# A change to a kernel

A Trainium2 kernel in raw Bass. Each change is traced through the code before it is run; then its result is given, and at the end why.

## The inputs

From the reference program:

~~~python
D_MODEL = 1024
BATCH = 1
SEQ = 512
DEPTH = 1
CTX_LEN = 256
GRID_W = 64
HY_WIDTH = 512
HY_BANDS = 16
HY_EMB = 2 * HY_BANDS + 1
HY_FILTER_ORDER = 64
HY_DECAY_TARGET = 1e-2
HY_DECAY_SHORT = 0.3
HY_DECAY_LONG = 1.5
RW_HEADS = 8
RW_HEAD = 64
RW_WIDTH = RW_HEADS * RW_HEAD
LORA_W = 64
LORA_A = 64
LORA_G = 128
RW_LN_EPS = 64e-5
SCAN_DIRECTIONS = (False, True)
HY_COLS = 3 * HY_WIDTH
RW_COLS = 3 * RW_WIDTH + LORA_W + LORA_A + LORA_G
GATE_COLS = 2 * D_MODEL
IN_COLS = HY_COLS + RW_COLS + GATE_COLS
RW_SPLITS = (RW_WIDTH, 2 * RW_WIDTH, 3 * RW_WIDTH, 3 * RW_WIDTH + LORA_W, 3 * RW_WIDTH + LORA_W + LORA_A)
STATE_LO = RW_WIDTH
STATE_HI = 3 * RW_WIDTH + LORA_W + LORA_A
N_EXPERTS = 16
D_EXPERT = 2048
EC_CAPACITY = 2
NORM_EPS = 1e-6
DEPTH_2 = 2
CHUNK = 64
N_MIXERS = 2
N_HEADS = 16
HEAD_DIM = D_MODEL // N_HEADS
IDX_HEADS = 8
IDX_DIM = 64
TOPK_MAX = 256
Q_BLOCK = 128
ROPE_THETA = 10000.0
SSM_GROUP = 16
N_GROUPS = D_MODEL // SSM_GROUP
SSM_STATE = 64
def setup_inputs(seed=0):
    out = dict(first_inputs(seed))
    for name, value in second_inputs(seed + 1).items():
        if name != "x":
            out[name + "_2"] = value
    return out
def setup_inputs(seed=0):
    import zlib
    import numpy as np
    out = dict(_drawn_inputs(seed))
    spreads = {}
    factors = {'hy_ffn_b1': 3.422,
     'hy_freq': 3.239,
     'rw_ln_b': 3.473,
     'norm_mix_2': 8.0,
     'norm_ffn_2': 6.951,
     'attn_q_gain_2': 8.0,
     'attn_k_gain_2': 8.0,
     'ssm_a_re_2': 64.0,
     'ssm_a_im_2': 39.192,
     'ssm_log_dt_2': 47.376,
     'ssm_b_re_2': 51.28,
     'ssm_b_im_2': 53.08,
     'ssm_c_re_2': 51.896,
     'ssm_c_im_2': 56.672,
     'ffn_conv_b_2': 7.473}
    for name, (base, spread) in spreads.items():
        noise = np.random.default_rng([zlib.crc32(name.encode()), seed]).standard_normal(out[name].shape)
        drawn = base * np.exp(spread * noise) if base else spread * noise
        out[name] = jnp.asarray(drawn.astype(out[name].dtype))
    for name, factor in factors.items():
        out[name] = (out[name] * factor).astype(out[name].dtype)
    return out
~~~

## The kernel

This version passes the check below. Parts that the changes do not touch are left out, as marked.

~~~python
import math
from contextlib import ExitStack, contextmanager
import numpy as np
import concourse.bass as bass
import concourse.mybir as mybir
F32 = mybir.dt.float32
I32 = mybir.dt.int32
ALU = mybir.AluOpType
ACT = mybir.ActivationFunctionType
AX = mybir.AxisListType
P = 128
D = 1024
DT = D // P
L = 512
LT = L // P
CTX = 256
CTT = CTX // P
# ... lines 18 to 45 left out
SLOTS = 3
SLOT_W = 4096
SSM_P = 64
SSM_C = 16
GROUPS = D // SSM_C
ST = GROUPS // 2
STEP = 8
STEP_PLACES = 2
# ... lines 54 to 64 left out
def stage(nc, *names):
    sems = [nc.alloc_semaphore(nc_name(nc, n)) for n in names]
    with nc.Block(no_gpsimd_drain=True) as block:
        yield (block, *sems)
    nc.clear_and_free_semaphores(sems)
    nc.all_engine_barrier()
# ... lines 71 to 82 left out
        self.eng.wait_ge(self.sem, self.n)
class WeightRing:
    def __init__(self, nc, ctx, chunks):
        self.buf = ctx.enter_context(sbuf(nc, "weight_ring", [P, SLOTS, SLOT_W], F32))
        first = next(n for n, c in enumerate(chunks) if c[0][0].tensor.name.startswith("in_exp_w"))
        self.lent = {SLOTS + i: (first + SLOTS, first + end) for i, end in enumerate(LENT_UNTIL)}
# ... lines 89 to 94 stand in the diff
        self.used = nc.alloc_semaphore("weights_used")
        self.chunks, self.issued, self.taken, self.parts = chunks, 0, 0, [0] * n_slots
        self.level, self.gates, self.slot, self.previous = {}, {}, [], []
        last = [-1] * n_slots
        for n in range(len(chunks)):
            usable = [i for i in range(n_slots) if i < SLOTS or self.lent[i][0] <= n < self.lent[i][1]]
            slot = min(usable, key=lambda i: last[i])
            self.slot.append(slot)
            self.previous.append(last[slot])
            last[slot] = n
# ... lines 105 to 110 stand in the diff
    def load_ahead(self, sync, taken_here):
        while self.issued < len(self.chunks):
            n = self.issued
            if self.previous[n] >= self.taken + taken_here or self.places[self.slot[n]] is None:
                break
            if self.previous[n] >= 0:
                sync.wait_ge(self.used, self.previous[n] + 1)
            if n in self.gates:
                sync.wait_ge(*self.gates[n])
            slot = self.slot[n]
            off = 0
            for src, shape in self.chunks[n]:
                width = int(np.prod(shape[1:]))
                dst = self.places[slot][0:shape[0], off:off + width]
                if len(shape) == 3:
                    dst = dst.rearrange("p (a b) -> p a b", a=shape[1])
                sync.dma_start(dst, src).then_inc(self.landed[slot], 16)
                self.parts[slot] += 1
                off += width
            self.level[n] = 16 * self.parts[slot]
            self.issued += 1
    def chunk(self, n):
        return self.places[self.slot[self.taken + n]]
# ... lines 134 to 138 left out
def shape_constants():
# ... lines 140 to 157 left out
    half = np.stack([h == e, h > e, h < e, h >= e, h <= e, pair, pair_t] + levels + levels_t, axis=1)
# ... lines 159 to 186 left out
    return {
        "k_square": f(square), "k_half": f(half), "k_dft": f(np.stack([cos, sin])),
# ... lines 189 to 201 left out
FRONT_MODS, LATE_MODS = 4, 8
def weight_chunks(I, s5_dram, s5_taps):
    w_in = I["w_in"][0]
    out = []
    out += [[rows(I["mod_w"][0], 0, 8, 512 * j, 512)] for j in range(FRONT_MODS)]
    out += [[rows(w_in, 0, 8, HY_COLS + 512 * j, min(512, RW_COLS - 512 * j))] for j in range(4)]
    out += [[rows(I["mod_w"][0], 0, 8, 512 * j, 512)] for j in range(FRONT_MODS, FRONT_MODS + LATE_MODS)]
# ... lines 209 to 213 left out
    for j in range(4):
        out += [[rows(w_in, 0, 8, GATE0 + 256 * j, 256), rows(w_in, 0, 8, GATE0 + D + 256 * j, 256)]]
        out += [[rows(I["hy_proj"][0], 0, 4, 256 * j, 256), rows(I["rw_proj"][0], 0, 4, 256 * j, 256)]]
    out += [[rows(I["w_out"][0], 4 * j, 4, 0, D)] for j in range(2)]
# ... lines 218 to 228 left out
    out += [[rows(I["attn_w_out_2"][0], 4 * j, 4, 0, D)] for j in range(2)]
    for i in range(2):
# ... lines 231 to 235 left out
        out += [[rows(I["ffn_w_down_2"][i], 4 * j, min(4, FF_T - 4 * j), 0, D)] for _ in range(2) for j in range(6)]
# ... lines 237 to 248 left out
class Core:
    def __init__(self, nc, ctx, I):
        def sb(name, shape, dt=F32):
            return ctx.enter_context(sbuf(nc, name, shape, dt))
        self.nc, self.I = nc, I
        self.square = sb("square", [P, N_SQ, P])
        self.half = sb("half_square", [P, N_HALF, 64])
        self.misc = sb("misc", [P, 16])
        self.cols = sb("cols", [P, COL_TILES * P])
        self.mod = sb("mod", [P, 48, 2])
        self.mod2 = sb("mod2", [P, 2, 48])
        self.x, self.hT = sb("x", [P, LT, D]), sb("h_T", [P, DT, L])
# ... lines 261 to 266 stand in the diff
        self.gain_cols, self.gain_tiles = sb("gain_cols", [P, 48]), sb("gain_tiles", [48, P])
        self.ps = ctx.enter_context(nc.psum_tensor("banks", [P, 8, 512], F32))
        self.result_stored = nc.alloc_semaphore("result_stored")
        self.s5_dram = nc.dram_tensor("s5_matrices", (4, 2, P, SLOT_W), F32, kind="Internal").ap()
        self.s5_taps = nc.dram_tensor("s5_steps", (P, ST, 2, P), F32, kind="Internal").ap()
        self.s5_tap_rows = nc.dram_tensor("s5_tap_rows", (P, 8, P), F32, kind="Internal").ap()
        self.rows_moved, self.s5_const_landed = nc.alloc_semaphore("rows_moved"), nc.alloc_semaphore("s5_const_landed")
        self.s5_blanked, self.s5_stored = nc.alloc_semaphore("s5_blanked"), nc.alloc_semaphore("s5_stored")
        self.ring = WeightRing(nc, ctx, weight_chunks(I, self.s5_dram, self.s5_taps))
        first = next(n for n, c in enumerate(self.ring.chunks) if c[0][0].tensor.name == "s5_matrices")
        self.ring.gates[first] = (self.s5_stored, 16 * 64)
# ... lines 278 to 280 left out
        return self.cols[:, COL[name] + j:COL[name] + j + n]
def load_constants(k):
    nc, I = k.nc, k.I
    with sbuf(nc, "param_rows", [P, COL_TILES, P], F32) as prow, \
            stage(nc, "consts_landed", "rows_cleared", "rows_landed", "turned", "columns") as \
            (block, consts_landed, rows_cleared, rows_landed, turned, columns):
# ... lines 287 to 297 stand in the diff
            act.wait_ge(rows_cleared, 1)
            for name, n in PARAMS:
                a = I[name]
                letters = " ".join("abcd"[:len(a.shape)])
                src = a.rearrange(f"{letters} -> ({letters})").rearrange("(r c) -> r c", c=P)
                r = 0
                while r < n:
                    at = COL[name] + r
                    m = min(n - r, P - at % P)
                    act.dma_start(prow[at % P:at % P + m, at // P, :], src[r:r + m, :]).then_inc(rows_landed, 16)
                    n_loads[0] += 1
# ... lines 309 to 315 stand in the diff
        @block.vector
        def _(dve):
            dve.memset(prow[:], 0.0).then_inc(rows_cleared, 1)
            dve.wait_ge(turned, COL_TILES)
            for t in range(COL_TILES):
                dve.tensor_copy(k.cols[:, t * P:t * P + P], k.ps[:, t // 4, (t % 4) * P:(t % 4) * P + P]).then_inc(columns, 1)
def silu_columns(k):
    with stage(k.nc, "cleared", "silu_done") as (block, cleared, silu_done):
        @block.sync
        def _(sync):
            k.ring.load_ahead(sync, 0)
# ... lines 327 to 340 left out
def modulation_columns(pe, k, part, bank, col0, n):
    for m in range(4):
        mm = pe.matmul(k.ps[:, bank, col0 + n * m:col0 + n * m + n], part[:, m * P:m * P + P], k.misc[:, 7:7 + n],
                       start=True, stop=True)
    return mm
class Spread:
    def __init__(self, nc, ctx, row_of):
        sb = lambda name, shape: ctx.enter_context(sbuf(nc, name, shape, F32))
        self.rows, self.row_of = 4 * len(row_of), row_of
        self.part = sb("mod_parts", [P, 2, 512])
        self.tiles = sb("mod_tiles", [self.rows, 4, P])
    def products(self, pe, k, chunk, bank):
        return modulation_product(pe, k, chunk, bank)
    def spread(self, queue, j, buf):
        row = self.row_of[j]
        return [queue.dma_start(self.tiles[4 * j:4 * j + 4, q, :],
                                self.part[32 * q + row:32 * q + row + 1, buf, :].rearrange("q (m c) -> q m c", m=4))
                for q in range(4)]
    def finish(self, k, outs):
        with stage(k.nc, "turned", "added") as (block, turned, added):
            @block.sync
            def _(sync):
                k.ring.load_ahead(sync, 0)
            @block.tensor
            def _(pe):
                for q in range(4):
                    mm = pe.matmul(k.ps[:, 0, 0:self.rows], self.tiles[:, q, :], k.sq("eye")[0:self.rows, 0:self.rows],
# ... lines 368 to 370 left out
            def _(dve):
                dve.wait_ge(turned, 1)
                row = 0
                for out, bias in outs:
                    n = bias.shape[1]
                    dve.tensor_tensor(out, k.ps[:, 0, row:row + n], bias, ALU.add).then_inc(added, 1)
                    row += n
def front(k, t, context, hT):
# ... lines 379 to 396 stand in the diff
        @block.tensor
        def _(pe):
            def turn_columns(j):
                pe.wait_ge(copied, j + 1)
                modulation_columns(pe, k, part[:, j, :], 4, 8 * j, 2).then_inc(columns, 1)
            for j in range(n_chunks):
                k.ring.wait(pe, j)
                modulation_product(pe, k, j, j).then_inc(products, 1)
# ... lines 405 to 411 stand in the diff
                    pe.wait_ge(factors, 1)
                if j >= 4:
                    pe.wait_ge(evac_a, j - 3)
                    pe.wait_ge(evac_v, j - 3)
                for u in range(tiles):
                    to = k.ps[:, a, u * P:u * P + P] if u < LT else k.ps[:, b, (u - LT) * P:(u - LT) * P + P]
                    mm = pe.transpose(to, target(u)[:, j * P:j * P + P], k.sq("eye"))
                mm.then_inc(turned, 1)
        @block.scalar
        def _(act):
            def copy(j):
# ... lines 423 to 438 stand in the diff
                c = j % 2
                to = hT[:, j, L:TOK] if c else hT[:, j, 0:L]
                act.activation(to, k.ps[:, pairs[j % 4][c], 0:CTX if c else L], ACT.Identity,
                               bias=k.mod[:, j:j + 1, c], scale=t[:, 8 * c + j:8 * c + j + 1]).then_inc(evac_a, 1)
        @block.vector
        def _(dve):
            link = Chain(dve, linked)
            link(dve.tensor_copy(t[:, 24:38], k.col("rw_mu", 0, 14)))
            link(dve.tensor_copy(t[:, 52:66], k.col("rw_mu", 14, 14)))
# ... lines 448 to 456 stand in the diff
                                   spread(k.col("mod_b", 0, 16), 2), ALU.add))
            link(dve.scalar_tensor_tensor(out=t[:, 0:8], in0=k.mod[:, 8:16, 0], scalar=1.0,
                                          in1=k.col("norm1_pre", 0, 8), op0=ALU.add, op1=ALU.mult))
            dve.scalar_tensor_tensor(out=t[:, 8:16], in0=k.mod[:, 8:16, 1], scalar=1.0,
                                     in1=k.col("norm1_pre", 0, 8), op0=ALU.add, op1=ALU.mult).then_inc(factors, 1)
            dve.wait_ge(factors, 1)
            for j in range(DT):
# ... lines 464 to 466 left out
                dve.tensor_scalar(to, k.ps[:, pairs[j % 4][c], 0:CTX if c else L], t[:, 8 * c + j:8 * c + j + 1],
                                  k.mod[:, j:j + 1, c], ALU.mult, ALU.add).then_inc(evac_v, 1)
    k.ring.done(n_chunks)
# ... lines 470 to 475 left out
def project_with_shifts(k, hT, tiles, taps, bias, dst, dst_ctx, ctx_tiles, n_chunks, source_read=None):
    nc = k.nc
    with stage(nc, "products", "middle", "sums", "sums_linked") as (block, products, middle, sums, linked):
        @block.sync
        def _(sync):
            k.ring.load_ahead(sync, n_chunks)
# ... lines 482 to 484 left out
        def _(pe):
            for i in range(tiles):
# ... lines 487 to 489 left out
                width = 4 if i // 4 < tiles // 4 else tiles % 4
# ... lines 491 to 500 left out
                mm.then_inc(products, 1)
        @block.scalar
        def _(act):
            for i in range(tiles):
                b = 2 * (i % 4)
                act.wait_ge(products, i + 1)
                if i % 4 == 3 or i == tiles - 1:
                    act.sem_inc(k.ring.used, 1)
                ins = act.activation(dst(i), k.ps[:, b, :], ACT.Identity, scale=taps[:, tiles + i:tiles + i + 1],
                                     bias=bias[:, i:i + 1] if bias is not None else 0.0)
                if i in ctx_tiles:
                    ins = act.activation(dst_ctx(i), k.ps[:, b + 1, 0:CTX], ACT.Identity,
                                         scale=taps[:, tiles + i:tiles + i + 1],
                                         bias=bias[:, i:i + 1] if bias is not None else 0.0)
                ins.then_inc(middle, 1)
        @block.vector
        def _(dve):
            link = Chain(dve, linked)
            for i in range(tiles):
                b = 2 * (i % 4)
                dve.wait_ge(middle, i + 1)
                before, after = taps[:, i:i + 1], taps[:, 2 * tiles + i:2 * tiles + i + 1]
# ... lines 523 to 526 left out
    k.ring.done(n_chunks)
def wrapped_sine(dve, act, link, arg, out, tmp):
    link(dve.tensor_scalar(tmp, arg, 1.0 / TWO_PI, ROUND, ALU.mult, ALU.add))
    link(dve.tensor_scalar(tmp, tmp, ROUND, None, ALU.subtract))
    for part in (PI2_A, PI2_B, PI2_C):
        link(dve.scalar_tensor_tensor(out=arg, in0=tmp, scalar=-part, in1=arg, op0=ALU.mult, op1=ALU.add))
# ... lines 533 to 535 left out
def hyena(k, hT, hy):
    nc, I = k.nc, k.I
    TILES = 3 * HY_T
    taps, bias = k.col("hy_conv_w", 0, 3 * TILES), k.col("hy_conv_b", 0, TILES)
# ... lines 540 to 555 left out
    with ExitStack() as ctx:
        sb = lambda name, shape: ctx.enter_context(sbuf(nc, name, shape, F32))
# ... lines 558 to 569 left out
        block, loads, window_landed, pe_done, act_done, dve_done, linked = ctx.enter_context(
# ... lines 571 to 779 left out
def rwkv_prepare(k, B):
    nc, I = k.nc, k.I
    groups = TOK // P
    with sbuf(nc, "squares", [P, RW_T, TOK], F32) as sqr, sbuf(nc, "lengths", [RW_T * 2, TOK], F32) as lengths, \
# ... lines 784 to 826 left out
        def _(act):
            def values(c):
                act.wait_ge(turned, c + 1)
                act.activation(B.vtok[:, 2 * c:2 * c + 2].rearrange("p c j n -> p (c j n)"), k.ps[:, 4 + c % 2, :],
                               ACT.Copy).then_inc(vtok_done, 1)
            for j in range(RW_T):
                act.activation(sqr[:, j, :], B.k[:, j, :], ACT.Square, scale=k.col("rw_k_k", j)).then_inc(squared, 1)
            values(0)
            act.wait_ge(summed, RW_T)
            act.activation(lengths[:], k.ps[0:2 * RW_T, 0:2, :].rearrange("p b n -> p (b n)")[:, 0:TOK], ACT.Sqrt).then_inc(rooted, 1)
# ... lines 837 to 841 left out
        def _(dve):
# ... lines 843 to 848 left out
            dve.wait_ge(rooted, 1)
            link(dve.tensor_scalar(lengths[:], lengths[:], 1e-12, None, ALU.max))
            dve.reciprocal(lengths[:], lengths[:]).then_inc(inverse, 1)
# ... lines 852 to 856 left out
def rwkv_scan(k, B, M):
# ... lines 858 to 866 left out
    tiles = [(j, c) for j in range(4) for c in range(2)]
# ... lines 868 to 916 left out
    half = lambda g: slice(64 * g, 64 * g + 64)
# ... lines 918 to 932 left out
    with sbuf(nc, "table", [P, 2], F32) as table, stage(nc, "pe_done", "act_done", "dve_done", "pool_done", "spread_even", "spread_odd") as \
# ... lines 934 to 959 left out
        def _(pe):
# ... lines 961 to 1013 left out
            def products(name, n, d, bank, left, right):
# ... lines 1015 to 1118 left out
        def _(act):
# ... lines 1120 to 1124 left out
            def copy(name, to, bank):
                act.wait_ge(pe_done, pe_n[name])
                ev(name, act.activation(to, k.ps[:, bank, :], ACT.Copy))
            def inverse_decay(n, d):
                if n:
                    act.wait_ge(pe_done, pe_n[("Rt" if latent(n - 1) else "M", n - 1, d)])
                act.wait_ge(dve_done, dve_n[("D", n) if d else ("c", n, 0)])
# ... lines 1132 to 1139 left out
            for n in range(ROUNDS):
                if n:
                    act.wait_ge(dve_done, dve_n[("D", n - 1)])
# ... lines 1143 to 1150 left out
                for d in range(2):
                    for j in range(4):
                        ins = act.activation(W["TT"][:, d, j * P:j * P + P], k.ps[:, (5, 7)[d], j * P:j * P + P], ACT.Sigmoid,
                                             bias=k.col("rw_a0", 4 * d + j))
# ... lines 1155 to 1189 left out
        def _(dve):
# ... lines 1191 to 1219 left out
            for n in range(ROUNDS):
# ... lines 1221 to 1232 left out
                ev(("D", n), dve.tensor_tensor(run("E", 1), spread(B.total[:], 65), run("S", 1), ALU.subtract))
# ... lines 1234 to 1301 left out
def rwkv_finish(k, B, out):
# ... lines 1303 to 1315 left out
    with stage(nc, "gate_landed", "scaled", "copied", "pe_done", "act_done", "dve_done") as (block, gate_landed, scaled, copied, pe_done, act_done, dve_done):
        @block.sync
        def _(sync):
            sync.dma_start(gup, k.I["rw_g_up"][0]).then_inc(gate_landed, 16)
            sync.dma_start(k.hT[:], k.h_rows).then_inc(k.h_stored, 16)
            sync.dma_start(k.x[:], k.I["x"][0].rearrange("(t p) n -> p t n", p=P)).then_inc(k.rows_landed, 16)
            k.ring.load_ahead(sync, 0)
# ... lines 1323 to 1329 stand in the diff
                for c, name in ((0, "norm_mix_2"), (1, "norm_ffn_2")):
                    pool.tensor_tensor(k.scales[:, i, 8 * c:8 * c + 8], k.mod2[:, i, 24 * c + 8:24 * c + 16], k.col(name, 8 * i, 8),
                                       ALU.mult).then_inc(scaled, 1)
                    pool.tensor_copy(k.gain_cols[:, 8 * (2 + 2 * i + c):8 * (3 + 2 * i + c)],
                                     k.mod2[:, i, 24 * c + 16:24 * c + 24]).then_inc(copied, 1)
            pool.wait_ge(scaled, 4)
# ... lines 1336 to 1339 left out
        def _(pe):
# ... lines 1341 to 1374 left out
            pe.wait_ge(copied, 4)
# ... lines 1376 to 1385 left out
        def _(act):
            for j in last:
# ... lines 1388 to 1390 left out
                act.activation(sq(j), B.y[:, j, :], ACT.Square).then_inc(act_done, 1)
            act.wait_ge(pe_done, pe_n[("head", RW_T - 1)])
            act.activation(stats, k.ps[0:2 * RW_T, 2, :], ACT.Sqrt, scale=1.0 / 64, bias=k.misc[0:2 * RW_T, 9:10]).then_inc(act_done, 1)
            act.wait_ge(pe_done, pe_n["rows"])
            act.activation(k.gain_tiles[:], k.ps[0:48, 6, 0:P], ACT.Copy).then_inc(act_done, 1)
        @block.vector
        def _(dve):
# ... lines 1398 to 1406 left out
            ev("scale", dve.scalar_tensor_tensor(out=B.fac[:, 16:24], in0=k.mod[:, 32:40, 0], scalar=1.0,
                                                 in1=k.col("norm2_pre", 0, 8), op0=ALU.add, op1=ALU.mult))
# ... lines 1409 to 1420 left out
            ev("inverse", dve.reciprocal(stats, stats))
# ... lines 1422 to 1427 left out
                ev(("add", j), dve.scalar_tensor_tensor(out=y, in0=y, scalar=k.col("rw_ln_b", j), in1=bonus(j), op0=ALU.add, op1=ALU.add))
# ... lines 1429 to 1431 left out
class RwkvBuffers:
    def __init__(self, nc, ctx, fac):
        sb = lambda name, shape: ctx.enter_context(sbuf(nc, name, shape, F32))
# ... lines 1435 to 1438 left out
        sb = lambda name, shape: ctx.enter_context(sbuf(nc, name, shape, F32))
# ... lines 1440 to 1446 left out
        sb = lambda name, shape: ctx.enter_context(sbuf(nc, "w_" + name, shape, F32))
# ... lines 1448 to 1479 left out
def mix_branches(k, hT, hy, rw, mixed, side):
# ... lines 1481 to 1487 left out
    with sbuf(nc, "gates", [P, 2, 2, L], F32) as gates, \
            stage(nc, "gate_products", "products", "gated", "linked", "mixed_done", *S5Build.SEMS) as \
            (block, gate_products, products, gated, linked, mixed_done, *side_sems):
# ... lines 1491 to 1502 left out
        def _(pe):
            for s in range(SLOTS_IN):
                i, part = s // 3, s % 3
# ... lines 1506 to 1517 left out
                else:
# ... lines 1519 to 1525 left out
                    mm.then_inc(products, 1)
# ... lines 1527 to 1535 left out
        def _(act):
            for s in range(SLOTS_IN):
                i, part = s // 3, s % 3
# ... lines 1539 to 1553 left out
        def _(dve):
            link, side_link = Chain(dve, linked), Chain(dve, side.sem["side_linked"])
            side.dve_blank(dve)
            def gate(i):
                dve.wait_ge(gated, i + 1)
                dve.wait_ge(products, i + 1)
# ... lines 1560 to 1586 left out
class NormTail:
    SEMS = ("squares", "roots", "inverses", "normed", "turned", "shifted_a", "shifted_v")
    def __init__(self, k, ctx, scale, shift, out, xn=None):
        sb = lambda name, shape: ctx.enter_context(sbuf(k.nc, name, shape, F32))
        self.k, self.scale, self.shift, self.out = k, scale, shift, out
        self.sqr, self.ss = sb("square_sum_terms", [P, D]), sb("tail_cols", [P, 3, LT])
        self.kept = xn is not None
        self.own = None if self.kept else sb("normed", [P, 2, D])
        self.xn = xn or (lambda t: self.own[:, t % 2, :])
    def signals(self, x_ready, sems):
        self.x_ready = x_ready
        self.squares, self.roots, self.inverses, self.normed, self.turned, self.shifted_a, self.shifted_v = sems
    def act_root(self, act, t):
        act.wait_ge(self.x_ready, t + 1)
        act.activation(self.sqr[:], self.k.x[:, t, :], ACT.Square, accum_out=self.ss[:, 0, t:t + 1]).then_inc(self.squares, 1)
        act.wait_ge(self.squares, t + 1)
        act.activation(self.ss[:, 1, t:t + 1], self.ss[:, 0, t:t + 1], ACT.Sqrt, scale=1.0 / D, bias=self.k.misc[:, 6:7]).then_inc(self.roots, 1)
    def dve_normed(self, dve, t):
        dve.wait_ge(self.roots, t + 1)
        dve.reciprocal(self.ss[:, 2, t:t + 1], self.ss[:, 1, t:t + 1]).then_inc(self.inverses, 1)
# ... lines 1607 to 1609 left out
        dve.tensor_scalar(self.xn(t), self.k.x[:, t, :], self.ss[:, 2, t:t + 1], None, ALU.mult).then_inc(self.normed, 1)
    def pe_turn(self, pe, t, banks):
        pe.wait_ge(self.normed, t + 1)
# ... lines 1613 to 1615 left out
    def act_shift(self, act, t, banks):
        act.wait_ge(self.turned, t + 1)
        for j in range(4):
            ins = act.activation(self.out[:, j, t * P:t * P + P], self.k.ps[:, banks[0], j * P:j * P + P], ACT.Identity,
                                 bias=self.shift[:, j:j + 1], scale=self.scale[:, j:j + 1])
# ... lines 1621 to 1627 left out
def to_residual(k, left, right, kts, gain, norm, tail=None, base=None, follow=None, load=None):
    nc = k.nc
    from_ring = right is None
    n_chunks = len(kts) if from_ring else 0
# ... lines 1632 to 1634 left out
    with ExitStack() as ctx:
        sb = lambda name, shape: ctx.enter_context(sbuf(nc, name, shape, F32))
        row, upd, ss = sb("gain_row", [P, D]), sb("update", [P, 2, D]), sb("norm_cols", [P, 3, LT])
        T = NormTail(k, ctx, *tail) if tail else None
        block, landed, tiles, squared, rooted, linked, x_ready, follow_landed, *sems = ctx.enter_context(
# ... lines 1640 to 1643 left out
        def _(sync):
            sync.wait_ge(k.gains_stored, 16)
            sync.dma_start(row[:], k.gains[gain:gain + 1, :].to_broadcast([P, D])).then_inc(landed, 16)
# ... lines 1647 to 1650 left out
        def _(pe):
# ... lines 1652 to 1669 left out
            for c, n_rows in enumerate(kts):
# ... lines 1671 to 1679 left out
                else:
                    for t in range(LT):
# ... lines 1682 to 1685 left out
                        mm.then_inc(tiles, 1)
# ... lines 1687 to 1704 left out
        def _(act):
            if norm or tail:
                act.activation(ss[:, 1, 0:1], k.misc[:, 6:7], ACT.Sqrt)
            for t in range(LT):
                if norm:
                    act.wait_ge(tiles, t + 1)
                    if t >= 2:
                        act.wait_ge(x_ready, t - 1)
                    act.activation(upd[:, t % 2, :], k.ps[:, 2 * t:2 * t + 2, :].rearrange("p b n -> p (b n)"), ACT.Square,
                                   accum_out=ss[:, 0, t:t + 1]).then_inc(squared, 1)
                    act.wait_ge(squared, t + 1)
                    act.activation(ss[:, 1, t:t + 1], ss[:, 0, t:t + 1], ACT.Sqrt, scale=1.0 / D, bias=k.misc[:, 6:7]).then_inc(rooted, 1)
# ... lines 1717 to 1724 left out
        def _(dve):
            link = Chain(dve, linked)
            dve.wait_ge(landed, 16)
            for t in range(LT):
                src = k.ps[:, 2 * t:2 * t + 2, :].rearrange("p b n -> p (b n)")
                dve.wait_ge(tiles, t + 1)
                if from_ring and t == LT - 1:
                    dve.sem_inc(k.ring.used, 1)
                if norm:
                    dve.wait_ge(rooted, t + 1)
# ... lines 1735 to 1750 left out
        sb = lambda name, shape: ctx.enter_context(sbuf(k.nc, name, shape, F32))
        self.xn, self.plain, self.place = xn, (scale, shift), place
# ... lines 1753 to 1756 left out
        self.scale, self.shift = self.mods[:, 0, :], self.mods[:, 1, :]
# ... lines 1758 to 1762 left out
def route(k, R, lent):
    nc, I = k.nc, k.I
    with ExitStack() as ctx:
        sb = lambda name, shape: ctx.enter_context(sbuf(nc, name, shape, F32))
# ... lines 1767 to 1770 left out
        block, maxed, exps, affd, turned, copied, positions, turned2, linked, slots_landed, mods_turned = ctx.enter_context(
# ... lines 1772 to 1796 left out
        def _(act):
            for t in range(LT):
                act.wait_ge(maxed, t + 1)
                act.activation(aff[:, t, :], k.ps[:, 2 * t, 0:N_EXP], ACT.Exp, bias=sm[:, 0, t:t + 1],
                               accum_out=sm[:, 1, t:t + 1]).then_inc(exps, 1)
            act.wait_ge(turned, 1)
            act.activation(affT[:], k.ps[0:N_EXP, 1, :], ACT.Copy).then_inc(copied, 1)
        @block.vector
        def _(dve):
# ... lines 1806 to 1815 left out
            dve.wait_ge(copied, 1)
# ... lines 1817 to 1828 left out
def experts(k, R, ye, total):
    nc = k.nc
    with ExitStack() as ctx:
        sb = lambda name, shape: ctx.enter_context(sbuf(nc, name, shape, F32))
# ... lines 1833 to 1948 left out
        def _(act):
# ... lines 1950 to 1955 left out
            def shifted(c):
                act.wait_ge(gathered, c + 1)
                for kt in range(4):
                    ins = act.activation(R.rows[:, c % 2, kt, :], k.ps[:, 4, kt * P:kt * P + P], ACT.Identity,
                                         bias=R.shift[:, kt:kt + 1], scale=R.scale[:, kt:kt + 1])
                ins.then_inc(rows_a, 1)
            shifted(0)
            for e in range(N_EXP):
# ... lines 1964 to 1967 left out
                if e % 2 == 0:
# ... lines 1969 to 1971 left out
                    act.activation(share[:], k.ps[:, 5, :], ACT.Copy).then_inc(share_done, 1)
# ... lines 1973 to 1978 left out
        def _(dve):
# ... lines 1980 to 1985 left out
            def add(e, place):
# ... lines 1987 to 1990 left out
                part = k.ps[:, 4:6, :].rearrange("p b n -> p (b n)")
# ... lines 1992 to 2018 left out
def first_layer(k, ctx):
    nc, I = k.nc, k.I
    silu_columns(k)
    with sbuf(nc, "factors", [P, 96], F32) as fac:
        with sbuf(nc, "rwkv_out", [P, RW_T, L], F32) as rw:
# ... lines 2024 to 2031 left out
            with sbuf(nc, "hyena_out", [P, HY_T, L], F32) as hy, ExitStack() as cw:
                hyena(k, k.hT, hy)
                xn = lambda t: (hy, rw)[t // 2][:, 2 * (t % 2):2 * (t % 2) + 2, :].rearrange("p j n -> p (j n)")
# ... lines 2035 to 2044 left out
                with ExitStack() as c2:
# ... lines 2046 to 2048 left out
                    with ExitStack() as c3:
                        R = Routing(k, c3, xn, fac[:, 16:24], k.mod[:, 24:32, 0], place)
# ... lines 2051 to 2067 left out
def first_values(k):
    def products(pe, t, middle):
# ... lines 2070 to 2078 left out
def first_unit(k, n, banks):
    def products(pe, t, middle):
# ... lines 2081 to 2089 left out
def attention_front(k, hT, qT, kT, v, mask, qscale):
    nc, I = k.nc, k.I
# ... lines 2092 to 2107 left out
    with ExitStack() as ctx:
        sb = lambda name, shape, dt=F32: ctx.enter_context(sbuf(nc, name, shape, dt))
# ... lines 2110 to 2113 left out
        sqr, relu, tmp, top8 = sb("squares", [P, 2, L]), sb("relu", [P, 2, L]), sb("rotated", [P, L]), sb("top8", [P, 8])
# ... lines 2115 to 2139 left out
        def _(pe):
            def project(s):
# ... lines 2142 to 2161 left out
                mm.then_inc(products, 1)
            for s in range(DONE, S + 1):
                if s < S:
                    project(s)
                if s in rope_at:
# ... lines 2167 to 2178 left out
                    if job[0] == "k":
# ... lines 2180 to 2182 left out
                        pe.matmul(k.ps[0:HEADS, 6, :], headsel[:, i, :], sqr[:, i % 2, :], start=i == 0, stop=i == 7).then_inc(squares_used, 1)
# ... lines 2184 to 2206 left out
        def _(act):
            for s in range(S + 1):
                if s < S:
# ... lines 2210 to 2214 left out
                    if s >= DONE:
                        act.wait_ge(products, s + 1 - DONE)
                    src = k.ps[:, value_bank(s), :]
                    if job[0] == "v":
                        act.activation(v[:, job[2], 512 * job[1]:512 * job[1] + 512], src, ACT.Copy).then_inc(evacuated, 1)
                    elif job[0] == "ki":
                        act.activation(wi_rows, src[64:64 + IDX_HEADS, :], ACT.Copy, scale=IDX_HEADS ** -0.5).then_inc(wi_done, 1)
                        act.activation(ki[0:64, :], src[0:64, :], ACT.Copy)
                        act.activation(ki[64:128, :], src[0:64, :], ACT.Copy).then_inc(evacuated, 1)
                    elif job[0] == "qi":
                        act.activation(tile[job], src, ACT.Copy).then_inc(evacuated, 1)
                        if job[1] == 0:
                            act.wait_ge(wi_turned, 1)
                            act.activation(wi[:].rearrange("p t h -> p (t h)"), k.ps[:, 7, 0:LT * IDX_HEADS], ACT.Copy).then_inc(wi_done, 1)
                    else:
# ... lines 2230 to 2236 left out
                        act.activation(sqr[:, i % 2, :], src, ACT.Square).then_inc(evacuated, 1)
# ... lines 2238 to 2248 left out
                if s == K_SUMS:
                    act.wait_ge(squares_used, 8)
                    act.wait_ge(eps_set, 2)
                    act.activation(rms_k[:], k.ps[0:HEADS, 6, :], ACT.Sqrt, scale=1.0 / HD, bias=eps[0:HEADS, 0:1]).then_inc(k_rooted, 1)
                if s == Q_SUMS:
                    act.wait_ge(squares_used, 16)
                    act.activation(rms_q[:], q_sums, ACT.Sqrt, scale=1.0, bias=eps[:, 1:2]).then_inc(q_rooted, 1)
        @block.vector
        def _(dve):
# ... lines 2258 to 2269 left out
            for s in range(S + 1):
# ... lines 2271 to 2297 left out
                if s == K_SUMS + 1:
                    dve.wait_ge(k_rooted, 1)
                    dve.reciprocal(rms_k[:], rms_k[:]).then_inc(k_inverted, 1)
# ... lines 2301 to 2313 left out
def attend(k, qT, kT, v, mask, qscale, oT):
# ... lines 2315 to 2319 left out
    with ExitStack() as ctx:
        sb = lambda name, shape: ctx.enter_context(sbuf(nc, name, shape, F32))
# ... lines 2322 to 2324 left out
        (block, scored, maxed, expd, turned, copied_a, copied_v, summed, inverted, widened, spread_out, kept, o_done) = ctx.enter_context(
            stage(nc, "scored", "maxed", "expd", "turned", "copied_a", "copied_v", "summed", "inverted", "widened", "spread_out", "kept", "o_done"))
# ... lines 2327 to 2382 left out
        def _(act):
            def exponentials(m):
                b, j = pairs[m]
                w = (b + 1) * P
                for i in range(2):
# ... lines 2388 to 2390 left out
                    if m % 4 == 0 and j >= 2:
                        act.wait_ge(inverted, j - 1)
                    act.activation(p[:, at(m, i), 0:w], s[:, at(m, i), 0:w], ACT.Exp, scale=-1.0, bias=low[:, at(m, i):at(m, i) + 1],
                                   accum_out=sums[:, j % 2, b, i:i + 1]).then_inc(expd, 1)
            def keep(j):
                act.wait_ge(summed, 4 * j + 4)
                act.activation(oT[:, j, :], k.ps[:, 6 + j % 2, :], ACT.Copy).then_inc(kept, 1)
            exponentials(0)
            for m in range(N):
# ... lines 2400 to 2407 left out
                act.activation(pT[:, at(m, 0), 0:(b + 1) * P], k.ps[:, 4, 0:(b + 1) * P], ACT.Copy).then_inc(copied_a, 1)
            keep(N // 4 - 1)
        @block.vector
        def _(dve):
            def masked(m):
                b, j = pairs[m]
                w = (b + 1) * P
                for i in range(2):
# ... lines 2416 to 2418 left out
                    dve.tensor_tensor_reduce(out=s[:, at(m, i), 0:w], in0=k.ps[:, at(m, i), 0:w], in1=mask[:, b, 0:w],
                                             scale=qscale[:, b, 2 * j + i:2 * j + i + 1], scalar=BIG, op0=ALU.add, op1=ALU.min,
                                             accum_out=low[:, at(m, i):at(m, i) + 1]).then_inc(maxed, 1)
            def invert(j):
                dve.wait_ge(expd, 8 * j + 8)
                dve.reciprocal(shares[:, j % 2, :, :], sums[:, j % 2, :, :]).then_inc(inverted, 1)
                dve.wait_ge(inverted, j + 1)
# ... lines 2426 to 2449 left out
    nc, I = k.nc, k.I
    with ExitStack() as ctx:
        sb = lambda name, shape, dt=F32: ctx.enter_context(sbuf(nc, name, shape, dt))
# ... lines 2453 to 2461 left out
def conv_ffn(k, hT, layer, steps_follow):
# ... lines 2463 to 2470 left out
    half = L // 2
# ... lines 2472 to 2476 left out
    with sbuf(nc, "ffn_act", [P, FF_T, L], F32) as out:
        with ExitStack() as ctx:
# ... lines 2479 to 2489 left out
            block, products, middle, conved, gated, linked, out_done, landed, summed, spent, finished, copied, updated, parts, joined, taken, readied = ctx.enter_context(
# ... lines 2491 to 2508 left out
            def _(sync):
# ... lines 2510 to 2516 left out
                sync.dma_start(row[:], k.gains[gain:gain + 1, :].to_broadcast([P, D])).then_inc(landed, 16)
# ... lines 2518 to 2531 left out
            def _(pe):
                for i in range(plain):
# ... lines 2534 to 2537 left out
                    if i == 0:
                        pe.sem_inc(products, 1)
# ... lines 2540 to 2636 left out
            def _(act):
# ... lines 2638 to 2642 left out
                def kind(u):
# ... lines 2644 to 2648 left out
                    for t in range(2):
                        ins = act.activation(conv[:, t, c, :], kinds[:, c, t, :], ACT.Identity, scale=tap(2 * j + t, c, 2),
                                             bias=k.col("ffn_conv_b_2", 44 * layer + 22 * c + 2 * j + t))
# ... lines 2652 to 2656 left out
                for i in range(plain):
# ... lines 2658 to 2662 left out
                    for c in range(2):
                        ins = act.activation(conv[:, i % 2, c, :], k.ps[:, bank(i, c), :], ACT.Identity, scale=tap(i, c, 2),
                                             bias=k.col("ffn_conv_b_2", 44 * layer + 22 * c + i))
# ... lines 2666 to 2863 left out
        sb = lambda name, shape: ctx.enter_context(sbuf(k.nc, name, shape, F32))
# ... lines 2865 to 2886 left out
        I = k.I
# ... lines 2888 to 2915 left out
        q, half = i // 2, i % 2
# ... lines 2917 to 3115 left out
        link(dve.scalar_tensor_tensor(out=CP[:, 1, :], in0=t1, scalar=-1.0, in1=t2, op0=ALU.mult, op1=ALU.subtract))
# ... lines 3117 to 3135 left out
def s5_steps(k, scale, shift, g, const):
    nc, I = k.nc, k.I
    with ExitStack() as ctx:
        sb = lambda name, shape: ctx.enter_context(sbuf(nc, name, shape, F32))
        hk, wide, sc2 = k.hT, sb("by_group", [P, 2, 8, 8]), sb("scales", [P, 2, GROUPS])
        places = sb("step_places", [P, STEP_PLACES, SLOT_W])
        U, z, m = sb("tokens", [P, 4, QT, 2, N_STEP]), sb("turned_in", [P, 2, 2, QC]), sb("products", [P, 2, 2, QC])
        ss, rstd = sb("squares", [P, STEP]), sb("inverse_rms", [P, 3, STEP])
# ... lines 3144 to 3230 left out
        def _(act):
            def take(q):
                act.wait_ge(turned, q + 1)
                src = k.ps[:, turn_bank[q]:turn_bank[q] + 2, :].rearrange("p b (t n) -> p (b t) n", n=P)
                for t in range(QT // 2 if q < shared else QT):
                    for h in range(2):
                        i = 32 * h + q * QT + t
                        ins = act.activation(U[:, q, t, h, :], src[:, t, 64 * h:64 * h + 64], ACT.Identity, scale=sc2[:, 0, i:i + 1],
                                             bias=sc2[:, 1, i:i + 1])
# ... lines 3240 to 3275 left out
        def _(dve):
# ... lines 3277 to 3282 left out
            for j in range(1, STEP, 2):
                dve.tensor_tensor_reduce(out=m[:, j // 4, j // 2 % 2, :], in0=hk[:, j, :], in1=hk[:, j, :], scale=1.0, scalar=0.0, op0=ALU.mult, op1=ALU.add,
                                         accum_out=ss[:, j:j + 1]).then_inc(squared, 1)
# ... lines 3286 to 3339 left out
        sb = lambda name, shape: ctx.enter_context(sbuf(nc, name, shape, F32))
# ... lines 3341 to 3447 left out
~~~

## The check

Each version is built for the chip and then run in the instruction-level simulator with its race detector on. The run must end, and the outputs must be finite and agree with the reference within bounds. A version can fail by a data race, a semaphore race, a deadlock, NaN or inf, wrong values, a read of memory that it has not written, or a refusal by the build. The simulator fills memory that was never written with NaN and refuses most reads of bytes that still belong to an earlier tile.

## Change 1, to the kernel above

~~~diff
--- before.py
+++ after.py
@@ -89,6 +89,8 @@
         steps = next(n for n, c in enumerate(chunks) if c[0][0].tensor.name == "s5_matrices")
         self.step_slots = [SLOTS + len(self.lent) + i for i in range(STEP_PLACES)]
         self.lent.update({i: (steps + SLOTS, steps + 8) for i in self.step_slots})
+        self.front_slot = SLOTS + len(self.lent)
+        self.lent[self.front_slot] = (SLOTS, FRONT_MODS)
         n_slots = SLOTS + len(self.lent)
         self.places = [self.buf[:, i, :] for i in range(SLOTS)] + [None] * len(self.lent)
         self.landed = [nc.alloc_semaphore(f"weights_landed_{i}") for i in range(n_slots)]
@@ -105,6 +107,8 @@
     def lend(self, aps):
         for i, ap in enumerate(aps):
             self.places[SLOTS + i] = ap
+    def lend_front(self, ap):
+        self.places[self.front_slot] = ap
     def lend_steps(self, aps):
         for i, ap in zip(self.step_slots, aps):
             self.places[i] = ap
@@ -261,6 +265,7 @@
         self.scales = sb("scales", [P, 2, 16])
         self.silu = sb("silu_c", [P, DT, 32])
         self.rows_landed, self.h_stored = nc.alloc_semaphore("rows_landed"), nc.alloc_semaphore("h_stored")
+        self.context_landed, self.half_landed = nc.alloc_semaphore("context_landed"), nc.alloc_semaphore("half_landed")
         self.gains_stored = nc.alloc_semaphore("gains_stored")
         self.h_rows = nc.dram_tensor("h_columns", (P, DT, L), F32, kind="Internal").ap()
         self.gains = nc.dram_tensor("gain_rows", (6, D), F32, kind="Internal").ap()
@@ -287,11 +292,13 @@
         @block.sync
         def _(sync):
             sync.dma_start(k.square[:], I["k_square"]).then_inc(consts_landed, 16)
-            sync.dma_start(k.half[:], I["k_half"]).then_inc(consts_landed, 16)
             sync.dma_start(k.misc[:], I["k_misc"]).then_inc(consts_landed, 16)
             k.ring.load_ahead(sync, 0)
             sync.dma_start(k.x[:], I["x"][0].rearrange("(t p) n -> p t n", p=P)).then_inc(k.rows_landed, 16)
-            sync.wait_ge(consts_landed, 48)
+            k.ring.lend_front(k.hT[:].rearrange("p j n -> p (j n)"))
+            k.ring.load_ahead(sync, 0)
+            sync.dma_start(k.half[:], I["k_half"]).then_inc(k.half_landed, 16)
+            sync.wait_ge(consts_landed, 32)
         n_loads = [0]
         @block.scalar
         def _(act):
@@ -309,7 +316,7 @@
                     r += m
         @block.tensor
         def _(pe):
-            pe.wait_ge(consts_landed, 48)
+            pe.wait_ge(consts_landed, 32)
             pe.wait_ge(rows_landed, 16 * n_loads[0])
             for t in range(COL_TILES):
                 pe.transpose(k.ps[:, t // 4, (t % 4) * P:(t % 4) * P + P], prow[:, t, :], k.sq("eye")).then_inc(turned, 1)
@@ -379,18 +386,19 @@
     nc = k.nc
     n_chunks, tiles = FRONT_MODS, CTT + LT
     pairs = ((5, 6), (0, 1), (2, 3), (7, 4))
-    xn = k.hT[:].rearrange("p (t j) n -> p t (j n)", t=LT)
     with ExitStack() as ctx:
         sb = lambda name, shape: ctx.enter_context(sbuf(nc, name, shape, F32))
-        part, sqr, ss = sb("mod_parts", [P, n_chunks, 512]), sb("squares", [P, D]), sb("mean_squares", [P, 3, tiles])
-        block, products, copied, columns, squares, rooted, normed, factors, turned, evac_a, evac_v, linked = ctx.enter_context(
-            stage(nc, "products", "copied", "columns", "squares", "rooted", "normed", "factors", "turned", "evac_a", "evac_v", "linked"))
+        xn, sqv = sb("x_normed", [P, LT, D]), sb("squares_v", [P, D])
+        part, sqr, ss = sb("mod_parts", [P, n_chunks, 512]), sb("squares", [P, CTT, D]), sb("mean_squares", [P, 3, tiles])
+        block, products, copied, columns, squares, squares_v, rooted, inverted, normed, normed_a, factors, turned, evac_a, evac_v, linked = ctx.enter_context(
+            stage(nc, "products", "copied", "columns", "squares", "squares_v", "rooted", "inverted", "normed", "normed_a", "factors", "turned", "evac_a", "evac_v", "linked"))
         source = lambda u: k.x[:, u, :] if u < LT else context[:, u - LT, :]
         target = lambda u: xn[:, u, :] if u < LT else context[:, u - LT, :]
         @block.sync
         def _(sync):
-            sync.dma_start(context, k.I["ctx"][0].rearrange("(t p) n -> p t n", p=P)).then_inc(k.rows_landed, 16)
+            sync.dma_start(context, k.I["ctx"][0].rearrange("(t p) n -> p t n", p=P)).then_inc(k.context_landed, 16)
             k.ring.load_ahead(sync, n_chunks)
+            sync.wait_ge(k.half_landed, 16)
             sync.wait_ge(evac_a, DT)
             sync.wait_ge(evac_v, DT)
             sync.dma_start(k.h_rows, hT[:, :, 0:L]).then_inc(k.h_stored, 16)
@@ -405,7 +413,8 @@
                 if j:
                     turn_columns(j - 1)
             turn_columns(n_chunks - 1)
-            pe.wait_ge(normed, tiles)
+            pe.wait_ge(normed, LT)
+            pe.wait_ge(normed_a, CTT)
             for j in range(DT):
                 a, b = pairs[j % 4]
                 if j == 3:
@@ -423,16 +432,19 @@
                 act.wait_ge(products, j + 1)
                 act.sem_inc(k.ring.used, 1)
                 act.activation(part[:, j, :], k.ps[:, j, :], ACT.Copy).then_inc(copied, 1)
-            for j in range(n_chunks - 1):
+            for j in range(n_chunks - 2):
                 copy(j)
-            act.wait_ge(k.rows_landed, 32)
-            for u in range(tiles):
-                if u:
-                    act.wait_ge(squares, u)
-                act.activation(sqr[:], source(u), ACT.Square, accum_out=ss[:, 0, u:u + 1]).then_inc(squares, 1)
-            act.wait_ge(squares, tiles)
+            act.wait_ge(k.context_landed, 16)
+            for u in range(LT, tiles):
+                act.activation(sqr[:, u - LT, :], source(u), ACT.Square, accum_out=ss[:, 0, u:u + 1]).then_inc(squares, 1)
+            copy(n_chunks - 2)
+            act.wait_ge(squares, CTT)
+            act.wait_ge(squares_v, LT)
             act.activation(ss[:, 1, :], ss[:, 0, :], ACT.Sqrt, scale=1.0 / D, bias=k.misc[:, 6:7]).then_inc(rooted, 1)
             copy(n_chunks - 1)
+            act.wait_ge(inverted, 1)
+            for u in range(LT, tiles):
+                act.activation(target(u), source(u), ACT.Identity, scale=ss[:, 2, u:u + 1], bias=0.0).then_inc(normed_a, 1)
             act.wait_ge(factors, 1)
             for j in range(DT):
                 act.wait_ge(turned, j + 1)
@@ -448,9 +460,15 @@
             link(dve.tensor_tensor(t[:, 38:52], t[:, 24:38], t[:, 52:66], ALU.add))
             link(dve.tensor_scalar(t[:, 38:52], t[:, 38:52], -1.0, 1.0, ALU.mult, ALU.add))
             link(dve.tensor_scalar(t[:, 66:70], k.col("rw_k_a", 0, 4), -1.0, 1.0, ALU.mult, ALU.add))
+            dve.wait_ge(k.rows_landed, 16)
+            for u in range(LT):
+                dve.tensor_tensor_reduce(out=sqv[:], in0=source(u), in1=source(u), scale=1.0, scalar=0.0, op0=ALU.mult, op1=ALU.add,
+                                         accum_out=ss[:, 0, u:u + 1]).then_inc(squares_v, 1)
+                dve.wait_ge(squares_v, u + 1)
             dve.wait_ge(rooted, 1)
-            link(dve.reciprocal(ss[:, 2, :], ss[:, 1, :]))
-            for u in range(tiles):
+            dve.reciprocal(ss[:, 2, :], ss[:, 1, :]).then_inc(inverted, 1)
+            dve.wait_ge(inverted, 1)
+            for u in range(LT):
                 dve.tensor_scalar(target(u), source(u), ss[:, 2, u:u + 1], None, ALU.mult).then_inc(normed, 1)
             dve.wait_ge(columns, n_chunks)
             link(dve.tensor_tensor(k.mod[:, 0:16, :], k.ps[:, 4, 0:32].rearrange("p (t i) -> p t i", i=2),
@@ -1323,7 +1341,7 @@
             sync.wait_ge(act_done, act_n["rows"])
             sync.dma_start(k.gains.rearrange("g (j p) -> (g j) p", p=P), k.gain_tiles[:]).then_inc(k.gains_stored, 16)
             sync.wait_ge(k.h_stored, 32)
-            sync.wait_ge(k.rows_landed, 48)
+            sync.wait_ge(k.rows_landed, 32)
         @block.gpsimd
         def _(pool):
             for i in range(2):
~~~

### Trace

1. The diff, hunk by hunk.
   - `WeightRing.__init__`: `front_slot`, lent for chunks `(SLOTS, FRONT_MODS)` = (3, 4); one more entry in `places`, `landed`, `last`.
   - `lend_front`: sets `places[front_slot]`.
   - `Core`: semaphores `context_landed` and `half_landed`.
   - `load_constants` sync: the `half` load moves to `half_landed`; `k.hT` is lent and `load_ahead` runs again; `consts_landed` wait 48 to 32. PE: the same 48 to 32.
   - `front` buffers: `xn` becomes its own [P, 4, 1024], `sqv` [P, 1024] is new, `sqr` becomes [P, 2, 1024]; semaphores `squares_v`, `inverted`, `normed_a` are new. Sync: context goes to `context_landed`; a wait on `half_landed`.
   - `front` PE: waits `normed` 4 and `normed_a` 2.
   - `front` ACT: squares and scaling of the two context tiles only; the copies are reordered.
   - `front` DVE: squares and scaling of the four x tiles.
   - `rwkv_finish`: `rows_landed` wait 48 to 32.

2. Slot indices. The keys of `lent` before the hunk run contiguously from `SLOTS`, with the step slots last, so `SLOTS + len(self.lent)` is the next free index. `n_slots` and `places` are formed afterwards and include it. `lend` and `lend_steps` write lower indices. No collision.

3. Slot assignment by hand. n=0, 1, 2 take slots 0, 1, 2. At n=3 the usable set is 0, 1, 2 and `front_slot`, with `last` 0, 1, 2, -1, so chunk 3 takes `front_slot` with `previous` -1. n=4 takes slot 0 (previous 0), n=5 slot 1 (previous 1), n=6 slot 2 (previous 2), n=7 slot 0 (previous 4). Before, the previous values at 4, 5, 6 were 1, 2, 3; from n=7, while only the three ring slots are usable, both versions have previous n-3. Only the labels rotate, to (n-1)%3. Printed code addresses chunks through `places[self.slot[...]]`, so rotation is harmless there.

4. Does the first `load_ahead(sync, 0)` stop correctly? Chunks 0 to 2 issue; at n=3 `self.places[self.slot[n]] is None` breaks. After `lend_front`, chunk 3 passes both tests: -1 is below 0 and the place exists. At n=4, `0 >= 0 + 0` breaks. The same test stops `silu_columns`. In `front`, `load_ahead(sync, 4)` issues 4, 5, 6 behind `used` 1, 2, 3, and stops at 7 since 4 >= 4.

5. Shape of the lent place. `k.hT` is [P, 8, 512], rearranged to [P, 4096] = `SLOT_W`. Chunk 3 is `rows(..., 0, 8, 1536, 512)`, 8 × 512 = 4096 columns per partition. The whole tensor is filled, and PE waits on `landed` through `k.ring.wait(pe, 3)`; its `level` of 16 was recorded in `load_constants`, before PE is traced.

6. Could something write or read `k.hT` while chunk 3 sits there? The old `xn` did live in `k.hT`; the new one is a separate allocation, so the DVE scaling no longer overwrites the chunk. The parameter `hT` of `front` is indexed to `hT[:, j, L:TOK]`, wider than `k.hT`, hence another tensor. The next printed write is `sync.dma_start(k.hT[:], k.h_rows)` in `rwkv_finish`, a later stage behind `all_engine_barrier`. The range (3, 4) keeps any later chunk out. Closed.

7. Slot reuse. Chunk 4 overwrites slot 0 after `used` >= 1. ACT raises `used` in `copy(0)` after `products` >= 1, and `products` is attached to PE's product of chunk 0. The Trainium skill's PSUM page says engine-attached updates fire on completion. Chunks 5 and 6 follow with 2 and 3. `landed[0]` goes 16 then 32, the second load issued only after PE passed the first, so no increments mix.

8. `half`. Is it read before it lands? The printed work of `load_constants` and `front` uses `k.sq("eye")`, which is `square`. `sync.wait_ge(k.half_landed, 16)` precedes the end of `front`, and the barrier orders later stages. The body of `silu_columns` and of `modulation_product` is left out; nothing printed there names `half`.

9. `consts_landed` now receives two loads, square and misc: 32 in all. Both printed waits ask 32, so no hang, and the clear at stage end follows sync's wait for the full count.

10. Row counts. `rows_landed` gets 16 from x in `load_constants` and 16 from x in `rwkv_finish`: 32, matching the new wait. `h_stored` is unchanged. DVE waits 16 for the first load. `context_landed` gets one 16 and ACT waits 16. Separating them also removes two DMAs in flight on one semaphore, the mixture the Trainium skill's DMA page warns about.

11. ACT in `front`. `copy(0)`, `copy(1)`, the context wait, then u=4 and u=5: squares into `sqr[:, 0]` and `sqr[:, 1]`, sums into `ss[:, 0, 4]` and `ss[:, 0, 5]`. The outputs are disjoint, so no wait is needed between them. `copy(2)`, then waits `squares` 2 and `squares_v` 4; Sqrt reads all six columns, four from DVE and two from ACT. `copy(3)`, then `inverted` 1; scaling reads `ss[:, 2, 4:6]`, written by the DVE reciprocal, and overwrites `context` in place. The earlier reads of `context` completed at `squares` 2. In and out are the same pattern with the same element order. Identity with `bias=0.0` and an AP scale occurs in `project_with_shifts`. ACT touches no x tile, so its lost wait on rows leaves nothing uncovered.

12. DVE. `dve.wait_ge(k.rows_landed, 16)`, then u=0..3: `tensor_tensor_reduce` with both inputs the same SBUF tile, hence one start quadrant, scale 1.0, scalar 0.0, mult, add. The form is the same as the sum of squares in `s5_steps`. `sqv` is rewritten on each trip; `dve.wait_ge(squares_v, u + 1)` stands between. Then rooted, reciprocal, and a wait on its own `inverted` before `ss[:, 2, u]` is read as a scalar. The skill's stale-scalar warning for two DVE operations is met by that wait. `xn[:, u, :]` is written for all four u, 1024 wide.

13. Is there a cycle? ACT's Sqrt needs DVE's four reductions, which need only the x load. DVE's `rooted` needs ACT's `copy(2)`, which needs PE product 2. PE at j=2 waits `copied` 2 in `turn_columns(1)`, from `copy(1)`; at j=3 it waits `copied` 3 from `copy(2)`; afterwards `copied` 4 from `copy(3)`, which follows Sqrt. DVE's `columns` 4 comes after its own `normed`. ACT's `inverted` comes after `rooted` and `copy(3)`. Sync issues the context load before its `used` waits. Every chain ends at a load.

14. PE and PSUM. Products use banks 0 to 3, columns bank 4; transposes start in 5 and 6, then 0 and 1. All four copies are done once `turn_columns(3)` passed `copied` 4. The transposes read `xn` after `normed` 4 and `context` after `normed_a` 2, both exact totals. `factors` still guards bank 4 at j=3.

15. Space. `front` grows by 16 + 4 + 4 = 24 KiB a partition, to 36 KiB for `xn`, `sqv`, `sqr` and `mod_parts`. The larger of the other live sizes that can be read are ring 48, `x` 16, `k.hT` 16, `rw` 8, the TOK-wide `hT` 24 (for TOK = 768) and context 8 KiB: 156 KiB together with the 36. The constants are partly left out, so the total cannot be formed; against about 208 KiB usable, the known part leaves roughly 50 KiB.

16. Weighing. No printed line leads to a fault. The riskiest access is chunk 3's DMA into `k.hT` two stages early; it is closed by `sb("x_normed", [P, LT, D])`, which moves the former writer away. What remains is unprinted: space, and an unseen wait on `rows_landed` or use of `half`. The forecast is a pass.

Verdict before the run: it passes the check (chance of passing: 88 in 100).

### Result

The version passed the check.

## Why change 1 passed

A near version failed with a semaphore race:

~~~text
SemaphoreRace: Activation (I-326) increments semaphore 124:squares_39 from 4 to 5 and is not ordered after DVE (I-371)'s wait for it >= 1, which can be met by DVE (I-23683) (incremented it to 1) and also by this update: on hardware the wait may pass after either.
~~~

From that version to this one (the hunks that bear on the fault; one other is left out):

~~~diff
--- before.py
+++ after.py
@@ -391,6 +391,6 @@
         xn, sqv = sb("x_normed", [P, LT, D]), sb("squares_v", [P, D])
         part, sqr, ss = sb("mod_parts", [P, n_chunks, 512]), sb("squares", [P, CTT, D]), sb("mean_squares", [P, 3, tiles])
-        block, products, copied, columns, squares, rooted, inverted, normed, normed_a, factors, turned, evac_a, evac_v, linked = ctx.enter_context(
-            stage(nc, "products", "copied", "columns", "squares", "rooted", "inverted", "normed", "normed_a", "factors", "turned", "evac_a", "evac_v", "linked"))
+        block, products, copied, columns, squares, squares_v, rooted, inverted, normed, normed_a, factors, turned, evac_a, evac_v, linked = ctx.enter_context(
+            stage(nc, "products", "copied", "columns", "squares", "squares_v", "rooted", "inverted", "normed", "normed_a", "factors", "turned", "evac_a", "evac_v", "linked"))
         source = lambda u: k.x[:, u, :] if u < LT else context[:, u - LT, :]
         target = lambda u: xn[:, u, :] if u < LT else context[:, u - LT, :]
@@ -439,10 +439,11 @@
                 act.activation(sqr[:, u - LT, :], source(u), ACT.Square, accum_out=ss[:, 0, u:u + 1]).then_inc(squares, 1)
             copy(n_chunks - 2)
-            act.wait_ge(squares, tiles)
+            act.wait_ge(squares, CTT)
+            act.wait_ge(squares_v, LT)
             act.activation(ss[:, 1, :], ss[:, 0, :], ACT.Sqrt, scale=1.0 / D, bias=k.misc[:, 6:7]).then_inc(rooted, 1)
             copy(n_chunks - 1)
             act.wait_ge(inverted, 1)
             for u in range(LT, tiles):
-                act.activation(target(u), source(u), ACT.Copy, scale=ss[:, 2, u:u + 1]).then_inc(normed_a, 1)
+                act.activation(target(u), source(u), ACT.Identity, scale=ss[:, 2, u:u + 1], bias=0.0).then_inc(normed_a, 1)
             act.wait_ge(factors, 1)
             for j in range(DT):
@@ -463,6 +464,6 @@
             for u in range(LT):
                 dve.tensor_tensor_reduce(out=sqv[:], in0=source(u), in1=source(u), scale=1.0, scalar=0.0, op0=ALU.mult, op1=ALU.add,
-                                         accum_out=ss[:, 0, u:u + 1]).then_inc(squares, 1)
-                dve.wait_ge(squares, u + 1)
+                                         accum_out=ss[:, 0, u:u + 1]).then_inc(squares_v, 1)
+                dve.wait_ge(squares_v, u + 1)
             dve.wait_ge(rooted, 1)
             dve.reciprocal(ss[:, 2, :], ss[:, 1, :]).then_inc(inverted, 1)
~~~

The change splits the sums of squares between ACT (two context tiles) and DVE (four x tiles), and both feed one Sqrt. The easiest place to break was the count that tells each engine its sums are done.

The near version let both engines raise `squares`. DVE then waited `dve.wait_ge(squares, u + 1)` on its own reduction, though ACT's `then_inc(squares, 1)` could meet that wait. The message names exactly this: Activation (I-326) raises `squares_39` from 4 to 5, unordered after DVE (I-371)'s wait for >= 1, which DVE (I-23683) also meets.

This version keeps one producer per count: DVE uses `squares_v`, ACT uses `squares`, and Sqrt waits `act.wait_ge(squares, CTT)` (2) and `act.wait_ge(squares_v, LT)` (4). The deciding rule comes from the message: a wait must not be satisfiable by an increment that it does not count and that is ordered neither after the wait nor after the increments that it counts.

On a chip the harm of this race in the near version is likely nil (not run). Its Sqrt waited for all six increments, and the early DVE wait guards only rewrites of `sqv`, whose contents no printed line reads. The `Copy` to `Identity` edit is not tied to the message.

The trace in hindsight. The forecast was right.

Step 11 came nearest to deciding it: it waits on `squares` 2 and `squares_v` 4 and counts six columns, "four from DVE and two from ACT". Step 12 has DVE wait on `squares_v`. Neither says why two semaphores are needed, and step 16 ranked the chunk 3 load into `k.hT` as riskiest instead, so the closest hazard was closed without being named.

Step 8 (unseen use of `half`) and step 15 (space) rested on left-out lines; the pass settles both for the build and simulator.

To carry over. When work that one engine counted on a semaphore is split over two engines, check that each partial wait can be met only by the increments it means; give each engine its own semaphore and wait for both totals at the join.
